# A change to a kernel

A Trainium2 kernel in raw Bass. Each change is traced through the code before it is run; then its result is given, and at the end why.

## The inputs

From the reference program:

~~~python
D_MODEL = 1024
BATCH = 1
SEQ = 256
DEPTH = 2
N_META = 16
EXPAND = 2
D_INNER = EXPAND * D_MODEL
BLOCK = 128
ROPE_THETA = 10000.0
EPS = 1e-6
NEG_INF = -1e30
MLA_HEADS = 8
MLA_Q_RANK = 384
MLA_KV_RANK = 256
MLA_NOPE = 128
MLA_ROPE = 64
MLA_QK = MLA_NOPE + MLA_ROPE
MLA_V = 128
MLA_WIDTH = MLA_HEADS * MLA_V
SWA_HEADS = 8
SWA_KV_HEADS = 2
SWA_REP = SWA_HEADS // SWA_KV_HEADS
SWA_HEAD_DIM = 128
SWA_WINDOW = 128
SWA_WIDTH = SWA_HEADS * SWA_HEAD_DIM
SWA_KV_WIDTH = SWA_KV_HEADS * SWA_HEAD_DIM
LRU_WIDTH = D_INNER
LRU_BLOCKS = 16
LRU_BLOCK_DIM = LRU_WIDTH // LRU_BLOCKS
LRU_C = 8.0
CONV_WIDTH = 4
CONV_PAD_LEFT = 2
CONV_PAD_RIGHT = 1
EVEN_SPLITS = (MLA_Q_RANK, MLA_KV_RANK, MLA_ROPE, SWA_WIDTH, SWA_KV_WIDTH, SWA_KV_WIDTH, D_INNER)
EVEN_IN = MLA_Q_RANK + MLA_KV_RANK + MLA_ROPE + SWA_WIDTH + 2 * SWA_KV_WIDTH + D_INNER
ODD_SPLITS = (LRU_WIDTH, D_INNER)
ODD_IN = LRU_WIDTH + D_INNER
N_EVEN = (DEPTH + 1) // 2
N_ODD = DEPTH // 2
CHUNK = 64
def setup_inputs(seed=0):
    out = dict(first_inputs(seed))
    for name, value in second_inputs(seed + 1).items():
        if name != "x":
            out[name + "_2"] = value
    return out
def setup_inputs(seed=0):
    import zlib
    import numpy as np
    out = dict(_drawn_inputs(seed))
    spreads = {}
    factors = {'norm_g': 7.154,
     'mla_g_q_lat': 8.0,
     'mla_g_kv_lat': 8.0,
     'mla_g_qn': 8.0,
     'mla_g_kn': 8.0,
     'swa_g_qn': 8.0,
     'swa_g_kn': 8.0,
     'swa_sink': 8.0,
     'lru_b_a': 64.0,
     'lru_b_x': 62.419,
     'lb_logits_2': 200.0,
     'hgrn_norm_2': 200.0,
     'lru_conv_b': 8.0,
     'ffn1_norm_2': 8.0,
     'ffn1_w_gate_2': 7.73,
     'ffn1_w_up_2': 7.203,
     'ffn1_w_down_2': 7.214,
     'mix_norm_2': 36.601,
     'pool_w_2': 5.001,
     'pool_scale_2': 51.553,
     'w_pool_proj_2': 4.983,
     'ffn2_norm_2': 8.0,
     'ffn2_w_gate_2': 7.696,
     'ffn2_w_up_2': 7.245,
     'ffn2_w_down_2': 7.247,
     'w_hgrn_proj_2': 3.05}
    for name, (base, spread) in spreads.items():
        noise = np.random.default_rng([zlib.crc32(name.encode()), seed]).standard_normal(out[name].shape)
        drawn = base * np.exp(spread * noise) if base else spread * noise
        out[name] = jnp.asarray(drawn.astype(out[name].dtype))
    for name, factor in factors.items():
        out[name] = (out[name] * factor).astype(out[name].dtype)
    return out
~~~

## The kernel

This version passes the check below. Parts that the changes do not touch are left out, as marked.

~~~python
from contextlib import ExitStack, contextmanager
import numpy as np
import concourse.bass as bass
from concourse import mybir
F32 = mybir.dt.float32
F32R = mybir.dt.float32r
U32 = mybir.dt.uint32
ALU = mybir.AluOpType
ACT = mybir.ActivationFunctionType
AX_X = mybir.AxisListType.X
P = 128
D = 1024
DC = D // P
N_META = 16
SEQ = 256
T1 = N_META + SEQ
T2 = SEQ
EPS = 1e-6
LAYERS = 2
NEVER = -1e30
RING = 6
RAW = 3
LEAD = 4
# ... lines 24 to 31 left out
MIX_SLABS = M_MIX + 2 * DC
LAYER_SLABS = 2 * FFN_SLABS + MIX_SLABS + 1
# ... lines 34 to 41 stand in the diff
    return (0, 8, 20, 32)[g]
def o_gate(g):
# ... lines 44 to 46 left out
O_SLABS = 56
LRU_SLABS = 8
WHOLE_SLABS = LRU_SLABS + 8
WHOLE = 4
O_RING = O_SLABS - WHOLE_SLABS
# ... lines 52 to 68 left out
def odd_place(kind, n, q=0):
# ... lines 70 to 74 left out
NH = 8
QK_SCALE = (192 ** -0.5, 128 ** -0.5)
ROWS = ((0, 96), (96, 96), (192, 80))
CONV = 4
C_N0, C_N1, C_CN, C_QN, C_QR, C_KN, C_KR, C_SQ, C_SK, C_SINK, C_CW, C_CB, C_BA, C_BX, C_LAM = (
    0, 8, 16, 21, 22, 23, 24, 25, 26, 27, 35, 99, 115, 147, 179)
# ... lines 81 to 92 left out
        self.eng, self.sem, self.base, self.k = eng, sem, 0, 0
    def up(self, ins):
        ins.then_inc(self.sem, 1)
        self.k += 1
    def wait(self):
        self.eng.wait_ge(self.sem, self.base + self.k)
    def step(self, ins):
        self.up(ins)
        self.wait()
# ... lines 102 to 108 left out
def f32(ap):
    return ap.bitcast(F32)
def program(nc, stream, x0, cols, rope, mats, band, levels, inv_count, out):
    slabs = stream.shape[0]
    ncols = cols.shape[1]
    with ExitStack() as ctx:
        def sb(name, shape, dt=F32):
            return ctx.enter_context(nc.sbuf_tensor(name, shape, dt))
        def sem(name):
            return ctx.enter_context(nc.semaphore(name))
        PS = ctx.enter_context(nc.psum_tensor("PS", [P, 8, 512], F32))
# ... lines 120 to 122 left out
        X = sb("X", [P, DC, T1])
        zf = sb("zf", [P, DC, T1])
        YH = sb("YH", [P, 16, T1], F32R)
        YL = sb("YL", [P, 16, T1], F32R)
        zH, zL = YH[:, 0:DC, :], YL[:, 0:DC, :]
        cH, cL = YH[:, DC:DC + 5, :], YL[:, DC:DC + 5, :]
        hH = sb("hH", [P, 2, T1], F32R)
        hL = sb("hL", [P, 2, T1], F32R)
        rs = sb("rs", [P, 3])
        diag = sb("diag", [P, 3 * 96])
        ident = sb("ident", [P, P])
        C = sb("C", [P, ncols])
        ones = sb("ones", [P, P])
        warm = sb("warm", [P, 2])
        lb = sb("lb", [P, 12, LAYERS, HEADS])
        sp = sb("sp", [P, 4, 32])
        rms = sb("rms", [P, 8])
        qscale = sb("qscale", [P, 2 * NH, 3])
# ... lines 141 to 147 stand in the diff
        def part(*dims):
            n = int(np.prod(dims))
# ... lines 150 to 157 left out
        QN, QR, KN, KR = part(NH, T1), part(4, T1), part(NH, T1), part(NH, T1)
        halves = part(2)
        QS, KS, G = part(NH, T1), part(2, T1), part(16, T1)
        PE_, SQPE, PER = part(T1), part(T1), part(T1)
        VM, VS = part(3, 1024), part(3, 256)
        at_xg = taken[0]
        XG, RT = part(2, 2, T1), part(2, T1)
        TAB = part(4, T1)
        swap64, swap128 = part(P), part(P)
        cf = G[:, 0:5, :]
        csq = zf
        usq = [zf[:, 3 * b:3 * b + 3, :] for b in range(2)]
        UR = zf[:, 6:8, :]
        ROT = [G[:, 12:14, :], G[:, 14:16, :]]
# ... lines 172 to 177 stand in the diff
        LA, LW, LI = part(2, 8, T1), part(2, 8, T1), part(2, 8, T1)
        GR, GS = part(2, 4, T2), part(4, T2)
# ... lines 180 to 197 left out
        hi_ready, lo_ready, w_used = sem("hi_ready"), sem("lo_ready"), sem("w_used")
        x_loaded, p_loaded, c_loaded, x_ready = sem("x_loaded"), sem("p_loaded"), sem("c_loaded"), sem("x_ready")
# ... lines 200 to 209 left out
        job_out, m_loaded = sem("job_out"), sem("m_loaded")
        csq_ready, css_done, cms_ready, croot_ready = sem("csq_ready"), sem("css_done"), sem("cms_ready"), sem("croot_ready")
# ... lines 212 to 218 stand in the diff
        whole_landed, whole_used = [sem(f"whole_landed{i}") for i in range(WHOLE)], sem("whole_used")
        tap_done, xc_ready, lru_done, lru_out = sem("tap_done"), sem("xc_ready"), sem("lru_done"), sem("lru_out")
# ... lines 221 to 252 left out
        def even(k):
            return Slab(0, 0).at(k)
        def odd(k):
            return Slab(0, 0).at(E_SLABS + k)
        def highs(s):
            return s.n + 1
# ... lines 259 to 267 stand in the diff
            return sum(kind != "mk" for kind, _ in UNITS[:i])
        block = ctx.enter_context(nc.Block())
        @block.sync
        def _(sp):
            sp.dma_start(X[:], x0).then_inc(x_loaded, 16)
            sp.dma_start(ident[:], mats[:, 2, :]).then_inc(p_loaded, 16)
            sp.dma_start(C[:], cols).then_inc(p_loaded, 16)
            for s in range(RAW):
                sp.dma_start(raw[:, s, :], stream[s]).then_inc(landed[s], 16)
            sp.dma_start(TAB[:], rope).then_inc(c_loaded, 16)
            for i, m in enumerate((swap64, swap128)):
                sp.dma_start(m, mats[:, i, :]).then_inc(c_loaded, 16)
# ... lines 280 to 286 stand in the diff
                    sp.wait_ge(lo_ready, turn * RAW + s - RAW + 1)
                    sp.dma_start(raw[:, s, :], stream[turn * RAW + s + WHOLE_SLABS]).then_inc(landed[s], 16)
            for n in range((slabs - WHOLE_SLABS) // RAW * RAW, slabs - WHOLE_SLABS):
                sp.wait_ge(lo_ready, n - RAW + 1)
                sp.dma_start(raw[:, n % RAW, :], stream[n + WHOLE_SLABS]).then_inc(landed[n % RAW], 16)
# ... lines 292 to 296 left out
        def _(pool):
            step = Count(pool, pool_step)
            pool.memset(ones[:], 1.0).then_inc(consts, 1)
            pool.memset(warm[:], 1.0).then_inc(warm_ready, 1)
            pool.memset(stat[:], 0.0).then_inc(consts, 1)
            pool.memset(qscale[:], 1.0).then_inc(consts, 1)
# ... lines 303 to 352 left out
        def _(act):
            step = Count(act, act_step)
            def split(s):
                act.wait_ge(landed[s.slot % RAW], (s.turn * (RING // RAW) + s.slot // RAW + 1) * 16)
                if not (isinstance(s.turn, int) and s.turn == 0):
                    act.wait_ge(w_used, s.n - RING + 1)
                act.activation(w_hi[:, s.slot, :], raw[:, s.slot % RAW, :], ACT.Copy).then_inc(hi_ready, 1)
# ... lines 360 to 379 left out
                def high(c):
                    act.wait_ge(x_ready, xr + c // 2 + 1)
                    act.activation(zH[:, c, 0:T2], X[:, c, XO:], ACT.Copy, scale=C[:, bass.ds(col + c, 1)]).then_inc(xhi_done, 1)
# ... lines 383 to 416 left out
            def mixer(lay, e):
# ... lines 418 to 466 left out
                def exps(j, m):
                    act.wait_ge(ps_ready, lay * 8 + j + 1)
                    ml, mr = tree(M, m)
                    if j:
                        act.wait_ge(lv_done, lay * 9 + j + 1)
                        act.activation(ml, tree(Sf, m)[0], ACT.Exp).then_inc(ex_ready, 1)
                    act.activation(mr, tree(Pf, m)[1], ACT.Exp).then_inc(ex_ready, 1)
# ... lines 474 to 493 left out
                act.wait_ge(w_used, base.at(M_PW).n + 1)
                for g in range(4):
                    ps = lay * C_LAYER + C2 + C_PS + g
                    last = act.activation(pH[:, g, :], PS[:, 6 + g // 2, (g % 2) * T2:(g % 2 + 1) * T2], ACT.Copy,
                                          scale=C[:, ps:ps + 1])
# ... lines 499 to 509 left out
                act.activation(dH, zf[:, 4:8, 0:T2], ACT.Copy).then_inc(ghi_ready, 1)
                for m in range(DC):
                    split(base.at(mix_p(m) + LEAD))
                    if m:
                        split(base.at(mix_o(m - 1) + LEAD))
# ... lines 515 to 533 stand in the diff
                elif kind == "mk":
                    last = act.activation(usq[b][:, 0:2, :], KN[:, pair, :], ACT.Square)
                elif kind == "mq":
# ... lines 537 to 539 left out
                else:
                    src, g = (KS[:, 0:2, :], C_SK) if kind == "sk" else (QS[:, pair, :], C_SQ)
# ... lines 542 to 544 left out
            def unit_root(i):
                if UNITS[i][0] in KEYS:
                    k = roots_before(i)
                    act.wait_ge(ums_ready, k + 1)
                    act.activation(UR, RT[:], ACT.Sqrt).then_inc(uroot_ready, 1)
            def even_layer():
                for i in range(5):
                    job(even(i), [(i, cf[:, i, :], P, T1)])
                act.wait_ge(job_out, 5)
                for c in range(5):
                    act.activation(csq[:, c, :], cf[:, c, :], ACT.Square).then_inc(csq_ready, 1)
                job(even(E_PE), [(5, PE_[:], P, T1)])
                for i in range(2):
# ... lines 558 to 600 stand in the diff
                    if n >= 2:
                        act.wait_ge(pv_done, n - 1)
                    act.activation(PT[b][0:96, 0:2, :], PS[0:96, 3:5, 0:T1], ACT.Copy)
# ... lines 604 to 619 stand in the diff
                        act.wait_ge(lb_d, 1)
                        act.activation(lb[:, 1], lb[:, 0], ACT.Exp).then_inc(lb_a, 1)
# ... lines 622 to 625 left out
            def odd_layer():
                def tap(g, r):
# ... lines 628 to 632 left out
                    act.wait_ge(w_used, s.n + 1)
                    w = C_CW + 32 + n
                    act.activation(XC[:, g % 2, r, :], PS[:, odd_bank("u", n), 0:T1], ACT.Identity, scale=C[:, w:w + 1],
                                   bias=C[:, C_CB + n:C_CB + n + 1]).then_inc(tap_done, 1)
# ... lines 637 to 679 left out
                def high(g, r):
                    n = 4 * g + r
                    act.wait_ge(oy_ready, n + 1)
                    act.activation(YH[:, 8 + n, 0:T2], GR[:, g % 2, r, :], ACT.Copy).then_inc(oyhi_ready, 1)
# ... lines 684 to 737 left out
        def _(dve):
            step = Count(dve, dve_step)
            def split(s):
                dve.wait_ge(hi_ready, highs(s))
                dve.tensor_tensor(w_lo[:, s.slot, :], raw[:, s.slot % RAW, :], f32(w_hi[:, s.slot, :]),
                                  ALU.subtract).then_inc(lo_ready, 1)
# ... lines 744 to 755 left out
                def low(c):
                    dve.wait_ge(zhi_ready, v * DC + c + 1)
                    dve.tensor_tensor(zL[:, c, 0:T], zf[:, c, 0:T], f32(zH[:, c, 0:T]), ALU.subtract).then_inc(zlo_ready, 1)
# ... lines 759 to 783 left out
                def low(c):
                    dve.wait_ge(xhi_done, e * DC + c + 1)
                    dve.scalar_tensor_tensor(zL[:, c, 0:T2], X[:, c, XO:], C[:, bass.ds(col + c, 1)], f32(zH[:, c, 0:T2]),
                                             ALU.mult, ALU.subtract).then_inc(xlo_done, 1)
# ... lines 788 to 835 left out
                def low(c):
                    v = (lay + 2) * DC + c + 1
                    dve.wait_ge(zhi_ready, v)
                    dve.tensor_tensor(nL[:, c, 0:T2], zf[:, c, 0:T2], f32(nH[:, c, 0:T2]), ALU.subtract).then_inc(zlo_ready, 1)
# ... lines 840 to 989 left out
            def even_layer():
                def c_norm():
                    dve.wait_ge(css_done, 2)
                    dve.tensor_scalar(RT[:, 0, :], PS[:, 0, 0:T1], 1.0 / 384, EPS, ALU.mult, ALU.add).then_inc(cms_ready, 1)
                    dve.tensor_scalar(RT[:, 1, :], PS[:, 1, 0:T1], 1.0 / 256, EPS, ALU.mult, ALU.add).then_inc(cms_ready, 1)
                def c_scale():
                    dve.wait_ge(croot_ready, 1)
                    step.step(dve.reciprocal(RT[:], RT[:]))
# ... lines 998 to 1026 stand in the diff
                    if kind in ("pe", "mq"):
                        dve.tensor_tensor(ROT[b][:, 0, :], PS[:, 2, 0:T1], TAB[:, 1, :], ALU.mult).then_inc(us_read, 1)
                        step.up(dve.tensor_tensor(XG[:, b, 0, :], XG[:, b, 0, :], TAB[:, 0, :], ALU.mult))
                    elif kind != "mk":
                        dve.tensor_tensor(ROT[b], PS[:, 2:4, 0:T1], TAB[:, 3:4, :].to_broadcast([P, 2, T1]), ALU.mult).then_inc(us_read, 1)
                        step.up(dve.tensor_tensor(XG[:, b], XG[:, b], TAB[:, 2:3, :].to_broadcast([P, 2, T1]), ALU.mult))
                def finish(i):
                    kind, j = UNITS[i]
                    b, pair = i % 2, slice(2 * j, 2 * j + 2)
                    if kind in KEYS:
                        dve.wait_ge(uroot_ready, roots_before(i) + 1)
# ... lines 1038 to 1042 left out
                    else:
# ... lines 1044 to 1048 left out
                        elif kind == "sq":
                            last = dve.tensor_tensor(QS[:, pair, :], ROT[b], XG[:, b], ALU.add)
                        else:
# ... lines 1052 to 1120 stand in the diff
                        middle_parts()
                    if k == 4:
                        last_parts()
                for c in range(0, DC, 2):
                    if c < DC - 2:
                        dve.wait_ge(sums_ready, c // 2 + 1)
                    else:
                        dve.wait_ge(w_used, even(E_SLABS - 1).n + 1)
# ... lines 1129 to 1149 left out
                    dve.scalar_tensor_tensor(GR[:, g % 2, r, :], GS[:, r, :], 1.0, PS[:, odd_bank("gate", n), 0:T2],
                                             ALU.add, ALU.mult).then_inc(gp_ready, 1)
# ... lines 1152 to 1164 left out
                def low(g, r):
                    n = 4 * g + r
                    dve.wait_ge(oyhi_ready, n + 1)
                    dve.tensor_tensor(YL[:, 8 + n, 0:T2], GR[:, g % 2, r, :], f32(YH[:, 8 + n, 0:T2]),
                                      ALU.subtract).then_inc(oylo_ready, 1)
# ... lines 1170 to 1220 left out
        def _(pe):
            def mm3(to, s, k, xh, xl, start, stop):
                wh, wl = w_hi[:, s.slot, k * P:(k + 1) * P], w_lo[:, s.slot, k * P:(k + 1) * P]
                pe.matmul(to, wh, xh, start=start, stop=False, skip_group_check=True)
                pe.matmul(to, wh, xl, start=False, stop=False, skip_group_check=True)
                return pe.matmul(to, wl, xh, start=False, stop=stop, skip_group_check=True)
# ... lines 1227 to 1241 left out
            def from_z(s, to, v=None, T=T2, xo=0):
                pe.wait_ge(lo_ready, s.n + 1)
                for k in range(DC):
                    if v is not None:
                        pe.wait_ge(zlo_ready, v * DC + k + 1)
                    last = mm3(to, s, k, zH[:, k, xo:xo + T], zL[:, k, xo:xo + T], k == 0, k == DC - 1)
                last.then_inc(w_used, 1)
                return last
            def down(s, xh, xl, first, last_one):
# ... lines 1251 to 1256 left out
                last.then_inc(w_used, 1)
# ... lines 1258 to 1260 left out
            def job(j, rows=P, width=T1):
                if j >= 4:
                    pe.wait_ge(job_out, j - 3)
                return PS[0:rows, 4 + j % 4, 0:width]
            def rows3(to, x, k, m0, m, s, at, width, start, stop):
                xh, xl = x[0][:, k, m0:m0 + m], x[1][:, k, m0:m0 + m]
                wh, wl = w_hi[:, s.slot, at:at + width], w_lo[:, s.slot, at:at + width]
                pe.matmul(to, xh, wh, start=start, stop=False, skip_group_check=True)
                pe.matmul(to, xh, wl, start=False, stop=False, skip_group_check=True)
                return pe.matmul(to, xl, wh, start=False, stop=stop, skip_group_check=True)
            def even_layer():
                for i in range(6):
                    from_z(even(i), job(i), 0 if i == 0 else None, T1)
                for c in range(5):
                    pe.wait_ge(csq_ready, c + 1)
# ... lines 1276 to 1318 stand in the diff
                    if i and UNITS[i - 1][0] == "mk":
                        pe.wait_ge(ums_ready, roots_before(i))
                    elif i:
                        pe.wait_ge(us_read, turns_before(i))
                    pe.wait_ge(usq_ready, i + 1)
                    if kind in ("mq", "sq"):
                        for a in range(2):
                            for t, (m0, m) in enumerate(ROWS):
                                to = PS[0:m, a, t:t + 1]
                                pe.matmul(to, usq[b][:, a, m0:m0 + m], ones[:, 0:1], start=True, stop=(kind == "sq"))
                                if kind == "mq":
# ... lines 1330 to 1363 stand in the diff
                    pe.wait_ge(p_ready, n + 1)
                    if n:
                        pe.wait_ge(pt_ready, n)
                    for kt, (k0, km) in enumerate(ROWS):
                        for t, (m0, m) in enumerate(ROWS):
                            last = pe.transpose(PS[0:km, 3 + kt, m0:m0 + m], SB[b][0:m, t, k0:k0 + km], ident[0:m, 0:m])
                    last.then_inc(t_done, 1)
# ... lines 1371 to 1402 stand in the diff
            def odd_layer():
# ... lines 1404 to 1443 left out
                        from_z(odd(o_gate(g) + r), tile("gate", n, 0, T2), None, T2, XO)
# ... lines 1445 to 1700 left out
    bias = np.where(seen, 0.0, NEVER).astype(np.float32)
    band = np.zeros((P, 3, T1), np.float32)
    for t, (m0, m) in enumerate(ROWS):
# ... lines 1704 to 1733 left out
~~~

## The check

Each version is built for the chip and then run in the instruction-level simulator with its race detector on. The run must end, and the outputs must be finite and agree with the reference within bounds. A version can fail by a data race, a semaphore race, a deadlock, NaN or inf, wrong values, a read of memory that it has not written, or a refusal by the build. The simulator fills memory that was never written with NaN and refuses most reads of bytes that still belong to an earlier tile.

## Change 1, to the kernel above

~~~diff
--- before.py
+++ after.py
@@ -34,8 +34,11 @@
 POOL_PAD = 16
 MIX_TILES = 28
 EARLY = 5
-E_C, E_PE, E_KS, E_QS, E_VS, E_Q, E_K, E_V, E_G, E_O = 0, 5, 6, 8, 16, 18, 24, 26, 28, 44
+E_C, E_PE, E_KS, E_QS, E_K, E_Q, E_V, E_VS, E_G, E_O = 0, 5, 6, 8, 16, 18, 24, 26, 28, 44
 E_SLABS = E_O + 16
+Q_ORDER = (4, 5, 0, 1, 2, 3)
+def even_source():
+    return list(range(E_K)) + [24, 25] + [18 + i for i in Q_ORDER] + [26, 27, 16, 17] + list(range(E_G, E_SLABS))
 GROUPS = 4
 LAST = GROUPS - 1
 def o_u(g):
@@ -141,7 +144,8 @@
         gain = sb("gain", [P, 1])
         fixed = sb("fixed", [P, 1])
         eps_col = fixed[:, 0:1]
-        stat = sb("stat", [P, 2, 3, 3])
+        stat = sb("stat", [P, 2, 4, 3])
+        nq, nsink = sb("nq", [P, NH, 3]), sb("nsink", [P, NH])
         sg, hf = zf[:, 0:2, 0:T2], zf[:, 2:4, 0:T2]
         work = sb("work", [P, 22464])
         taken = [0]
@@ -172,6 +176,7 @@
         zflat = zf[:, :, :].rearrange("p c t -> p (c t)")
         SB = [zflat[:, b * 3 * (T1 + 1):(b + 1) * 3 * (T1 + 1)].rearrange("p (a k) -> p a k", a=3) for b in range(2)]
         PT = [XG[:, :, :, :].rearrange("p a b t -> p (a b) t")[:, 0:3, :], TAB[:, 0:3, :]]
+        maskR, identR = [hH[:, 0, :], hH[:, 1, :], hL[:, 0, :]], hL[:, 1, 0:P]
         MASK = work[:, at_xg + 3 * T1:at_xg + 6 * T1].rearrange("p (a t) -> p a t", a=3)
         taken[0] = 0
         XC = part(2, 4, T1)
@@ -212,7 +217,7 @@
         cf_ready, chi_ready, clo_ready = sem("cf_ready"), sem("chi_ready"), sem("clo_ready")
         usq_ready, uss_done, ums_ready, uroot_ready, uout_ready = sem("usq_ready"), sem("uss_done"), sem("ums_ready"), sem("uroot_ready"), sem("uout_ready")
         us_read, qms_ready, qroot_ready = sem("us_read"), sem("qms_ready"), sem("qroot_ready")
-        silu_ready, s_done, nb_ready, e_done, p_ready = sem("silu_ready"), sem("s_done"), sem("nb_ready"), sem("e_done"), sem("p_ready")
+        ga_tanh, gate_ready, mr_ready, sink_done, s_done, nb_ready, e_done, p_ready = sem("ga_tanh"), sem("gate_ready"), sem("mr_ready"), sem("sink_done"), sem("s_done"), sem("nb_ready"), sem("e_done"), sem("p_ready")
         t_done, pt_ready, pv_done = sem("t_done"), sem("pt_ready"), sem("pv_done")
         y_ready, yhi_ready, ylo_ready = sem("y_ready"), sem("yhi_ready"), sem("ylo_ready")
         sp_d, sp_a = sem("sp_d"), sem("sp_a")
@@ -259,9 +264,13 @@
         RING_SOURCE, WHOLE_SOURCE = odd_source()
         def odd_bank(kind, n, q=0):
             return odd_place(kind, n, q)[0]
-        J_KS, J_QS, J_VS, J_Q, J_K, J_V, J_G, J_ODD = 6, 8, 16, 19, 31, 39, 45, 61
-        UNITS = [("pe", 0), ("sk", 0)] + [(kind, j) for j in range(4) for kind in ("mq", "mk", "sq")]
+        J_KS, J_QS, J_K, J_Q, J_V, J_VS, J_END = 6, 8, 16, 24, 36, 42, 45
+        EVEN_SOURCE = even_source()
+        UNITS = [("pe", 0), ("sk", 0)] + [(kind, j) for kind in ("sq", "mk", "mq") for j in range(4)]
+        UNIT_AT = (7, 9, 11, 12, 14, 16, 17, 18, 19, 20, 21, 22, 23, 24)
         KEYS = ("sk", "mk")
+        def y_slot(n):
+            return (n + NH) % (2 * NH)
         def roots_before(i):
             return sum(kind in KEYS for kind, _ in UNITS[:i])
         def turns_before(i):
@@ -280,7 +289,7 @@
             first = -(-(E_SLABS + O_RING) // RAW)
             for n in range(RAW, first * RAW):
                 sp.wait_ge(lo_ready, n - RAW + 1)
-                source = n if n < E_SLABS else E_SLABS + RING_SOURCE[n - E_SLABS] if n < E_SLABS + O_RING else n + WHOLE_SLABS
+                source = EVEN_SOURCE[n] if n < E_SLABS else E_SLABS + RING_SOURCE[n - E_SLABS] if n < E_SLABS + O_RING else n + WHOLE_SLABS
                 sp.dma_start(raw[:, n % RAW, :], stream[source]).then_inc(landed[n % RAW], 16)
             with sp.Fori(first, (slabs - WHOLE_SLABS) // RAW) as turn:
                 for s in range(RAW):
@@ -515,19 +524,19 @@
                     act.wait_ge(mf_ready, lay * DC + m + 1)
                     act.activation(hH[:, m % 2, 0:T2], hf[:, m % 2, :], ACT.Copy).then_inc(mhi_ready, 1)
                 split(base.at(mix_o(DC - 1) + LEAD))
-            def job(s, jobs, units=0):
+            def job(s, jobs):
                 split(s.at(LEAD))
                 act.wait_ge(w_used, s.n + 1)
-                if units:
-                    act.wait_ge(uout_ready, units)
                 for j, dst, rows, width in jobs:
                     act.activation(dst, PS[0:rows, 4 + j % 4, 0:width], ACT.Copy).then_inc(job_out, 1)
             def unit_squares(i):
                 kind, j = UNITS[i]
                 b, pair = i % 2, slice(2 * j, 2 * j + 2)
+                act.wait_ge(job_out, {"pe": 6, "sk": J_QS, "sq": J_QS + 2 * j + 2, "mk": J_K + 2 * j + 2, "mq": J_Q + 2 * j + 6}[kind])
                 if i >= 2:
                     act.wait_ge(uss_done, i - 1)
-                    act.wait_ge(uout_ready, i - 3 if UNITS[i - 2][0] == "mk" else i - 1)
+                    if kind != "mk":
+                        act.wait_ge(uout_ready, i - 1)
                 if kind == "pe":
                     act.activation(SQPE[0:64], PE_[0:64], ACT.Square)
                     last = act.activation(XG[:, b, 0, :], PE_[:], ACT.Copy, scale=C[:, C_KR:C_KR + 1])
@@ -558,43 +567,47 @@
                     job(even(E_KS + i), [(J_KS + i, KS[:, i, :], P, T1)])
                 act.wait_ge(cms_ready, 2)
                 act.activation(RT[:], RT[:], ACT.Sqrt).then_inc(croot_ready, 1)
+                def units_at(p):
+                    if p + 1 in UNIT_AT:
+                        unit_squares(UNIT_AT.index(p + 1))
+                    if p in UNIT_AT:
+                        unit_root(UNIT_AT.index(p))
+                units_at(E_KS)
+                units_at(E_KS + 1)
                 for i in range(8):
                     job(even(E_QS + i), [(J_QS + i, QS[:, i, :], P, T1)])
-                    if i == 1:
+                    units_at(E_QS + i)
+                    if i == 2:
                         for c in range(5):
                             act.wait_ge(cf_ready, c + 1)
                             act.activation(cH[:, c, :], cf[:, c, :], ACT.Copy).then_inc(chi_ready, 1)
-                split(even(E_VS + LEAD))
-                job(even(E_VS + 1), [(J_VS + t, VS[0:m, t, :], m, 256) for t, (_, m) in enumerate(ROWS)])
-                for i in range(6):
-                    job(even(E_Q + i), [(J_Q + a, QN[:, a, :] if a < 8 else QR[:, a - 8, :], P, T1) for a in (2 * i, 2 * i + 1)])
                 for i in range(2):
                     job(even(E_K + i), [(J_K + a, KN[:, a, :], P, T1) for a in range(4 * i, 4 * i + 4)])
+                    units_at(E_K + i)
+                for i, q in enumerate(Q_ORDER):
+                    job(even(E_Q + i), [(J_Q + 2 * i + a, QN[:, 2 * q + a, :] if q < 4 else QR[:, 2 * q + a - 8, :], P, T1) for a in range(2)])
+                    units_at(E_Q + i)
                 for i in range(2):
                     job(even(E_V + i), [(J_V + 3 * i + t, VM[0:m, t, 512 * i:512 * i + 512], m, 512) for t, (_, m) in enumerate(ROWS)])
-                act.wait_ge(job_out, J_G)
-                unit_squares(0)
-                for i in range(16):
-                    job(even(E_G + i), [(J_G + i, G[:, i, :], P, T1)], {12: 11, 14: 14}.get(i, 0))
-                    if i < len(UNITS):
-                        unit_root(i)
-                    if i + 1 < len(UNITS):
-                        unit_squares(i + 1)
-                act.wait_ge(job_out, J_ODD)
-                for c in range(4):
-                    act.activation(G[:, 4 * c:4 * c + 4, :], G[:, 4 * c:4 * c + 4, :], ACT.Silu).then_inc(silu_ready, 1)
+                    units_at(E_V + i)
+                split(even(E_VS + LEAD))
                 act.wait_ge(qms_ready, 1)
                 act.activation(qscale[:], qscale[:], ACT.Sqrt).then_inc(qroot_ready, 1)
+                job(even(E_VS + 1), [(J_VS + t, VS[0:m, t, :], m, 256) for t, (_, m) in enumerate(ROWS)])
                 def exps(n):
                     b, kind = n % 2, n // NH
-                    if kind == 0 and n >= 2:
+                    if n >= 2:
                         act.wait_ge(t_done, n - 1)
                     for t, (_, m) in enumerate(ROWS):
                         act.wait_ge(nb_ready, 3 * n + t + 1)
-                        src = PS[0:m, t, 0:T1] if kind == 0 else SB[b][0:m, t, :]
-                        dst = SB[b][0:m, t, 0:T1] if kind == 0 else SB[b][0:m, t, :]
-                        act.activation(dst, src, ACT.Exp, bias=stat[0:m, b, 1, t:t + 1], scale=qscale[0:m, n, t:t + 1] if kind == 0 else 1.0,
-                                       accum_out=stat[0:m, b, 2, t:t + 1]).then_inc(e_done, 1)
+                        act.activation(SB[b][0:m, t, 0:T1], PS[0:m, t, 0:T1], ACT.Exp, bias=stat[0:m, b, 1, t:t + 1],
+                                       scale=qscale[0:m, n, t:t + 1], accum_out=stat[0:m, b, 2, t:t + 1]).then_inc(e_done, 1)
+                    if kind:
+                        act.activation(stat[0:96, b, 3, :], stat[0:96, b, 1, :], ACT.Exp,
+                                       bias=C[0:96, C_SINK + n - NH:C_SINK + n - NH + 1]).then_inc(sink_done, 1)
+                def gate(n):
+                    act.wait_ge(w_used, even(E_G + n).n + 1)
+                    act.activation(G[:, n, :], PS[:, 7, 0:T1], ACT.Tanh, scale=0.5).then_inc(ga_tanh, 1)
                 def take_pt(n):
                     b = n % 2
                     act.wait_ge(t_done, n + 1)
@@ -604,16 +617,25 @@
                     act.activation(PT[b][0:80, 2, :], PS[0:80, 5, 0:T1], ACT.Copy).then_inc(pt_ready, 1)
                 def high(n):
                     act.wait_ge(y_ready, n + 1)
-                    act.activation(YH[:, n, :], G[:, n, :], ACT.Copy).then_inc(yhi_ready, 1)
-                for n in range(2 * NH + 3):
-                    if n < 2 * NH:
-                        exps(n)
-                    if 1 <= n <= 2 * NH:
-                        take_pt(n - 1)
-                    if n >= 3:
-                        high(n - 3)
+                    if n == NH:
+                        act.wait_ge(w_used, even(E_G + 15).n + 1)
+                    act.activation(YH[:, y_slot(n), :], G[:, n, :], ACT.Copy).then_inc(yhi_ready, 1)
+                for n in range(2 * NH):
+                    split(even(E_G + n + LEAD))
+                    exps(n)
+                    if n == 3:
+                        act.wait_ge(m_loaded, 16)
+                        for t in range(3):
+                            act.activation(maskR[t], MASK[:, t, :], ACT.Copy)
+                        act.activation(identR, ident[:], ACT.Copy).then_inc(mr_ready, 1)
+                    gate(n)
+                    take_pt(n)
+                    if 2 <= n < NH + 2:
+                        high(n - 2)
                 for k in range(16):
                     split(even(E_O + k + LEAD))
+                    if k < NH:
+                        high(NH + k)
                     if k == 1:
                         act.wait_ge(sp_d, 1)
                         act.activation(sp[:, 1], sp[:, 0], ACT.Exp, scale=-1.0).then_inc(sp_a, 1)
@@ -998,29 +1020,20 @@
                     for c in range(5):
                         dve.scalar_tensor_tensor(cf[:, c, :], cf[:, c, :], C[:, C_CN + c:C_CN + c + 1], RT[:, c // 3, :],
                                                  ALU.mult, ALU.mult).then_inc(cf_ready, 1)
-                for i in range(E_KS):
-                    split(even(i + LEAD))
-                split(even(E_KS + LEAD))
-                c_norm()
-                split(even(E_KS + 1 + LEAD))
-                c_scale()
-                for i in range(E_QS, E_G):
-                    split(even(i + LEAD))
-                    if i == E_QS + 1:
-                        for c in range(5):
-                            dve.wait_ge(chi_ready, c + 1)
-                            dve.tensor_tensor(cL[:, c, :], cf[:, c, :], f32(cH[:, c, :]), ALU.subtract).then_inc(clo_ready, 1)
                 def unit(i):
                     kind, j = UNITS[i]
                     b = i % 2
                     dve.wait_ge(uss_done, i + 1)
                     if kind in KEYS:
-                        k = roots_before(i)
-                        if k:
-                            dve.wait_ge(uroot_ready, k)
-                        dve.tensor_scalar(RT[:], PS[:, 0:2, 0:T1], 1.0 / (192 if kind[0] == "m" else 128), EPS,
-                                          ALU.mult, ALU.add).then_inc(ums_ready, 1)
-                    elif kind != "pe":
+                        if kind == "mk":
+                            dve.scalar_tensor_tensor(RT[:], PS[:, 0:2, 0:T1], 1.0 / 192, SQPE[:, None, :].to_broadcast([P, 2, T1]),
+                                                     ALU.mult, ALU.add).then_inc(ums_ready, 1)
+                        else:
+                            dve.wait_ge(cf_ready, 5)
+                            dve.tensor_scalar(RT[:], PS[:, 0:2, 0:T1], 1.0 / 128, EPS, ALU.mult, ALU.add).then_inc(ums_ready, 1)
+                    elif kind == "pe":
+                        step.step(dve.tensor_scalar(SQPE[:], PS[:, 0, 0:T1], 1.0 / 192, EPS, ALU.mult, ALU.add))
+                    else:
                         n = 2 * j if kind == "mq" else NH + 2 * j
                         dve.tensor_copy(qscale[0:96, n:n + 2, 0:2], PS[0:96, 0:2, 0:2])
                         dve.tensor_copy(qscale[0:80, n:n + 2, 2:3], PS[0:80, 0:2, 2:3])
@@ -1052,69 +1065,85 @@
                             step.step(dve.tensor_tensor(ROT[b], ROT[b], XG[:, b], ALU.add))
                             last = dve.tensor_tensor(KS[:], ROT[b], UR, ALU.mult)
                     last.then_inc(uout_ready, 1)
+                def units_at(p):
+                    if p - 1 in UNIT_AT:
+                        finish(UNIT_AT.index(p - 1))
+                    if p in UNIT_AT:
+                        unit(UNIT_AT.index(p))
+                for i in range(E_KS):
+                    split(even(i + LEAD))
                 step.up(dve.tensor_tensor(gain[:], C[:, C_QN:C_QN + 1], C[:, C_KN:C_KN + 1], ALU.mult))
+                split(even(E_KS + LEAD))
+                c_norm()
                 dve.wait_ge(c_loaded, 16 * 3)
                 dve.wait_ge(consts, 4)
-                for i in range(16):
-                    split(even(E_G + i + LEAD))
-                    if i < len(UNITS):
-                        unit(i)
-                    if 0 < i <= len(UNITS):
-                        finish(i - 1)
+                for p in range(E_KS + 1, E_VS):
+                    split(even(p + LEAD))
+                    if p == E_QS:
+                        c_scale()
+                    units_at(p)
+                    if p == E_QS + 3:
+                        for c in range(5):
+                            dve.wait_ge(chi_ready, c + 1)
+                            dve.tensor_tensor(cL[:, c, :], cf[:, c, :], f32(cH[:, c, :]), ALU.subtract).then_inc(clo_ready, 1)
+                split(even(E_VS + LEAD))
                 dve.wait_ge(uout_ready, len(UNITS))
                 step.up(dve.tensor_scalar(qscale[:, 0:NH], qscale[:, 0:NH], 1.0 / 192, EPS, ALU.mult, ALU.add))
                 dve.tensor_scalar(qscale[:, NH:], qscale[:, NH:], 1.0 / 128, EPS, ALU.mult, ALU.add).then_inc(qms_ready, 1)
+                split(even(E_VS + 1 + LEAD))
                 dve.wait_ge(qroot_ready, 1)
                 step.step(dve.reciprocal(qscale[:], qscale[:]))
+                step.up(dve.tensor_scalar(nsink[:], C[:, C_SINK:C_SINK + NH], -1.0, None, ALU.mult))
                 step.up(dve.tensor_scalar(qscale[:, 0:NH], qscale[:, 0:NH], QK_SCALE[0], None, ALU.mult))
                 step.step(dve.tensor_scalar(qscale[:, NH:], qscale[:, NH:], QK_SCALE[1], None, ALU.mult))
-                dve.wait_ge(m_loaded, 16)
+                step.step(dve.tensor_scalar(nq[:], qscale[:, NH:], -1.0, None, ALU.mult))
                 def shift(n):
-                    b, kind = n % 2, n // NH
-                    if kind:
-                        dve.wait_ge(t_done, n - 1)
-                        sink = C_SINK + n - NH
-                        step.up(dve.tensor_copy(SB[b][0:96, :, T1:T1 + 1], C[0:96, None, sink:sink + 1].to_broadcast([96, 3, 1])))
+                    b, kind, h = n % 2, n // NH, n % NH
                     for t, (_, m) in enumerate(ROWS):
                         dve.wait_ge(s_done, 3 * n + t + 1)
-                        src = PS[0:m, t, 0:T1]
+                        top = stat[0:m, b, 0, t:t + 1]
+                        step.step(dve.tensor_reduce(top, PS[0:m, t, 0:T1], AX_X, ALU.max))
                         if kind:
-                            step.step(dve.scalar_tensor_tensor(SB[b][0:m, t, 0:T1], src, qscale[0:m, n, t:t + 1], MASK[0:m, t, :],
-                                                               ALU.mult, ALU.add))
-                            src = SB[b][0:m, t, :]
-                        top = stat[0:m, b, 0, t:t + 1]
-                        step.step(dve.tensor_reduce(top, src, AX_X, ALU.max))
-                        if kind:
-                            last = dve.tensor_scalar(stat[0:m, b, 1, t:t + 1], top, -1.0, None, ALU.mult)
+                            last = dve.scalar_tensor_tensor(stat[0:m, b, 1, t:t + 1], top, nq[0:m, h, t:t + 1], nsink[0:m, h:h + 1],
+                                                            ALU.mult, ALU.min)
                         else:
                             last = dve.scalar_tensor_tensor(stat[0:m, b, 1, t:t + 1], top, -1.0, qscale[0:m, n, t:t + 1], ALU.mult, ALU.mult)
                         last.then_inc(nb_ready, 1)
                 def normalize(n):
-                    b = n % 2
+                    b, kind, h = n % 2, n // NH, n % NH
                     dve.wait_ge(e_done, 3 * n + 3)
+                    if kind:
+                        dve.wait_ge(sink_done, h + 1)
+                        step.step(dve.tensor_tensor(stat[0:96, b, 2, :], stat[0:96, b, 2, :], stat[0:96, b, 3, :], ALU.add))
                     step.up(dve.reciprocal(stat[0:96, b, 0, 0:2], stat[0:96, b, 2, 0:2]))
                     step.step(dve.reciprocal(stat[0:80, b, 0, 2:3], stat[0:80, b, 2, 2:3]))
                     for t, (_, m) in enumerate(ROWS):
                         last = dve.tensor_scalar(SB[b][0:m, t, 0:T1], SB[b][0:m, t, 0:T1], stat[0:m, b, 0, t:t + 1], None, ALU.mult)
                     last.then_inc(p_ready, 1)
+                def gate(n):
+                    dve.wait_ge(ga_tanh, n + 1)
+                    dve.scalar_tensor_tensor(G[:, n, :], G[:, n, :], 1.0, PS[:, 7, 0:T1], ALU.add, ALU.mult).then_inc(gate_ready, 1)
                 def gated(n):
                     dve.wait_ge(pv_done, n + 1)
-                    dve.wait_ge(silu_ready, n // 4 + 1)
-                    dve.tensor_tensor(G[:, n, :], PS[:, 6 + n % 2, 0:T1], G[:, n, :], ALU.mult).then_inc(y_ready, 1)
+                    dve.wait_ge(gate_ready, n + 1)
+                    dve.scalar_tensor_tensor(G[:, n, :], PS[:, 6, 0:T1], 0.5, G[:, n, :], ALU.mult, ALU.mult).then_inc(y_ready, 1)
                 def low(n):
                     dve.wait_ge(yhi_ready, n + 1)
-                    dve.tensor_tensor(YL[:, n, :], G[:, n, :], f32(YH[:, n, :]), ALU.subtract).then_inc(ylo_ready, 1)
-                for n in range(2 * NH + 4):
-                    if n < 2 * NH:
-                        shift(n)
-                    if 2 <= n < 2 * NH + 2:
-                        gated(n - 2)
-                    if n >= 4:
-                        low(n - 4)
-                    if n < 2 * NH:
-                        normalize(n)
+                    dve.tensor_tensor(YL[:, y_slot(n), :], G[:, n, :], f32(YH[:, y_slot(n), :]), ALU.subtract).then_inc(ylo_ready, 1)
+                for n in range(2 * NH):
+                    shift(n)
+                    split(even(E_G + n + LEAD))
+                    if n:
+                        gated(n - 1)
+                    normalize(n)
+                    gate(n)
+                    if 3 <= n < NH + 3:
+                        low(n - 3)
+                gated(2 * NH - 1)
                 for k in range(16):
                     split(even(E_O + k + LEAD))
+                    if k < NH:
+                        low(NH + k)
                     if k == 0:
                         first_parts()
                     if k == 2:
@@ -1276,43 +1305,6 @@
                     last = pe.matmul(PS[:, c // 3, 0:T1], ones[:], csq[:, c, :], start=(c in (0, 3)), stop=(c in (2, 4)))
                     if c in (2, 4):
                         last.then_inc(css_done, 1)
-                for i in range(2):
-                    from_z(even(E_KS + i), job(J_KS + i), None, T1)
-                for i in range(8):
-                    from_z(even(E_QS + i), job(J_QS + i), None, T1)
-                for i in range(2):
-                    s = even(E_VS + i)
-                    pe.wait_ge(lo_ready, s.n + 1)
-                    for t, (m0, m) in enumerate(ROWS):
-                        to = job(J_VS + t, m, 256)
-                        for c in range(4):
-                            last = rows3(to, (zH, zL), 4 * i + c, m0, m, s, c * 256, 256, i == 0 and c == 0, i == 1 and c == 3)
-                    last.then_inc(w_used, 1)
-                pe.wait_ge(clo_ready, 5)
-                for i in range(6):
-                    s = even(E_Q + i)
-                    pe.wait_ge(lo_ready, s.n + 1)
-                    for a in range(2):
-                        to = job(J_Q + 2 * i + a)
-                        for k in range(3):
-                            last = mm3(to, s, 3 * a + k, cH[:, k, :], cL[:, k, :], k == 0, k == 2)
-                    last.then_inc(w_used, 1)
-                for i in range(2):
-                    s = even(E_K + i)
-                    pe.wait_ge(lo_ready, s.n + 1)
-                    for a in range(4):
-                        to = job(J_K + 4 * i + a)
-                        for k in range(2):
-                            last = mm3(to, s, 2 * a + k, cH[:, 3 + k, :], cL[:, 3 + k, :], k == 0, k == 1)
-                    last.then_inc(w_used, 1)
-                for i in range(2):
-                    s = even(E_V + i)
-                    pe.wait_ge(lo_ready, s.n + 1)
-                    for t, (m0, m) in enumerate(ROWS):
-                        to = job(J_V + 3 * i + t, m, 512)
-                        for k in range(2):
-                            last = rows3(to, (cH, cL), 3 + k, m0, m, s, k * 512, 512, k == 0, k == 1)
-                    last.then_inc(w_used, 1)
                 def unit(i):
                     kind, j = UNITS[i]
                     b = i % 2
@@ -1330,34 +1322,79 @@
                                     pe.matmul(to, usq[b][:, 2, m0:m0 + m], halves[:, a:a + 1], start=False, stop=True)
                     elif kind in KEYS:
                         for a in range(2):
-                            more = SQPE[:] if kind == "mk" else None
-                            last = pe.matmul(PS[:, a, 0:T1], ones[:], usq[b][:, a, :], start=True, stop=more is None)
-                            if more is not None:
-                                last = pe.matmul(PS[:, a, 0:T1], ones[:], more, start=False, stop=True)
+                            last = pe.matmul(PS[:, a, 0:T1], ones[:], usq[b][:, a, :], start=True, stop=True)
+                    else:
+                        pe.matmul(PS[:, 0, 0:T1], ones[:], SQPE[:], start=True, stop=True)
                     if kind in ("pe", "mq"):
                         last = pe.matmul(PS[:, 2, 0:T1], swap64, XG[:, b, 0, :], start=True, stop=True)
                     elif kind != "mk":
                         for a in range(2):
                             last = pe.matmul(PS[:, 2 + a, 0:T1], swap128, XG[:, b, a, :], start=True, stop=True)
                     last.then_inc(uss_done, 1)
-                pe.wait_ge(c_loaded, 16 * 3)
-                for i in range(16):
-                    from_z(even(E_G + i), job(J_G + i), None, T1)
-                    if i < len(UNITS):
-                        unit(i)
+                def units_at(p):
+                    if p in UNIT_AT:
+                        unit(UNIT_AT.index(p))
+                for i in range(2):
+                    from_z(even(E_KS + i), job(J_KS + i), None, T1)
+                    if i == 0:
+                        pe.wait_ge(c_loaded, 16 * 3)
+                        pe.wait_ge(cms_ready, 2)
+                    units_at(E_KS + i)
+                for i in range(8):
+                    from_z(even(E_QS + i), job(J_QS + i), None, T1)
+                    units_at(E_QS + i)
+                pe.wait_ge(clo_ready, 5)
+                for i in range(2):
+                    s = even(E_K + i)
+                    pe.wait_ge(lo_ready, s.n + 1)
+                    for a in range(4):
+                        to = job(J_K + 4 * i + a)
+                        for k in range(2):
+                            last = mm3(to, s, 2 * a + k, cH[:, 3 + k, :], cL[:, 3 + k, :], k == 0, k == 1)
+                    last.then_inc(w_used, 1)
+                    units_at(E_K + i)
+                for i in range(6):
+                    s = even(E_Q + i)
+                    pe.wait_ge(lo_ready, s.n + 1)
+                    for a in range(2):
+                        to = job(J_Q + 2 * i + a)
+                        for k in range(3):
+                            last = mm3(to, s, 3 * a + k, cH[:, k, :], cL[:, k, :], k == 0, k == 2)
+                    last.then_inc(w_used, 1)
+                    units_at(E_Q + i)
+                for i in range(2):
+                    s = even(E_V + i)
+                    pe.wait_ge(lo_ready, s.n + 1)
+                    for t, (m0, m) in enumerate(ROWS):
+                        to = job(J_V + 3 * i + t, m, 512)
+                        for k in range(2):
+                            last = rows3(to, (cH, cL), 3 + k, m0, m, s, k * 512, 512, k == 0, k == 1)
+                    last.then_inc(w_used, 1)
+                    units_at(E_V + i)
+                for i in range(2):
+                    s = even(E_VS + i)
+                    pe.wait_ge(lo_ready, s.n + 1)
+                    for t, (m0, m) in enumerate(ROWS):
+                        to = job(J_VS + t, m, 256)
+                        for c in range(4):
+                            last = rows3(to, (zH, zL), 4 * i + c, m0, m, s, c * 256, 256, i == 0 and c == 0, i == 1 and c == 3)
+                    last.then_inc(w_used, 1)
                 pe.wait_ge(uout_ready, len(UNITS))
-                pe.wait_ge(job_out, J_ODD)
+                pe.wait_ge(job_out, J_END)
                 def scores(n):
                     kind, h = n // NH, n % NH
+                    if n == NH:
+                        pe.wait_ge(mr_ready, 1)
                     for t, (m0, m) in enumerate(ROWS):
                         if n:
-                            pe.wait_ge(nb_ready if n > NH else e_done, 3 * (n - 1) + t + 1)
+                            pe.wait_ge(e_done, 3 * (n - 1) + t + 1)
                         to = PS[0:m, t, 0:T1]
                         if kind == 0:
                             pe.matmul(to, QN[:, h, m0:m0 + m], KN[:, h, :], start=True, stop=False)
                             last = pe.matmul(to, QR[:, h // 2, m0:m0 + m], KR[:, h, :], start=False, stop=True)
                         else:
-                            last = pe.matmul(to, QS[:, h, m0:m0 + m], KS[:, h // 4, :], start=True, stop=True)
+                            pe.matmul(to, QS[:, h, m0:m0 + m], KS[:, h // 4, :], start=True, stop=False)
+                            last = pe.matmul(to, identR[:, 0:m], maskR[t], start=False, stop=True)
                         last.then_inc(s_done, 1)
                 def turned(n):
                     b = n % 2
@@ -1371,32 +1408,34 @@
                 def values(n):
                     b, kind, h = n % 2, n // NH, n % NH
                     pe.wait_ge(pt_ready, n + 1)
-                    if n >= 2:
-                        pe.wait_ge(y_ready, n - 1)
+                    if n:
+                        pe.wait_ge(y_ready, n)
                     for kt, (k0, km) in enumerate(ROWS):
                         v = VM[0:km, kt, h * P:(h + 1) * P] if kind == 0 else VS[0:km, kt, (h // 4) * P:(h // 4 + 1) * P]
-                        last = pe.matmul(PS[:, 6 + b, 0:T1], v, PT[b][0:km, kt, :], start=(kt == 0), stop=(kt == 2))
+                        last = pe.matmul(PS[:, 6, 0:T1], v, PT[b][0:km, kt, :], start=(kt == 0), stop=(kt == 2))
                     last.then_inc(pv_done, 1)
-                for n in range(2 * NH + 2):
-                    if n < 2 * NH:
-                        scores(n)
-                    if 1 <= n <= 2 * NH:
-                        turned(n - 1)
-                    if n >= 2:
-                        values(n - 2)
+                for n in range(2 * NH):
+                    scores(n)
+                    if n:
+                        values(n - 1)
+                        pe.wait_ge(gate_ready, n)
+                    from_z(even(E_G + n), PS[:, 7, 0:T1], None, T1)
+                    turned(n)
                 for k in range(16):
                     s = even(E_O + k)
                     pe.wait_ge(lo_ready, s.n + 1)
                     pe.wait_ge(ylo_ready, k + 1)
-                    for m in range(DC):
+                    for m in (0, 1, 2, 3, 4, 5, 7, 6) if k == 0 else range(DC):
                         if k == 0:
                             if m == 0:
-                                pe.wait_ge(nb_ready, 3 * 2 * NH)
+                                pe.wait_ge(e_done, 3 * 2 * NH)
                             elif m == 3:
-                                pe.wait_ge(pt_ready, 2 * NH)
-                            elif m >= 6:
-                                pe.wait_ge(y_ready, 2 * NH + m - 7)
-                        last = mm3(PS[:, m, 0:T1], s, m, YH[:, k, :], YL[:, k, :], k == 0, k == 15)
+                                values(2 * NH - 1)
+                            elif m == 7:
+                                pe.wait_ge(gate_ready, 2 * NH)
+                            elif m == 6:
+                                pe.wait_ge(y_ready, 2 * NH)
+                        last = mm3(PS[:, m, 0:T1], s, m, YH[:, y_slot(k), :], YL[:, y_slot(k), :], k == 0, k == 15)
                         if k == 15 and m in (1, 3, 5):
                             last.then_inc(sums_ready, 1)
                     last.then_inc(w_used, 1)
~~~

### Trace

1. Hunks in order.
   - Constants: slab order becomes K 16, Q 18, V 24, VS 26; `Q_ORDER` and `even_source` are new.
   - Buffers: `stat` grows to [P,2,4,3]; `nq`, `nsink` are new; `maskR`/`identR` alias `hH`/`hL`.
   - Semaphores: `silu_ready` goes; `ga_tanh`, `gate_ready`, `mr_ready`, `sink_done` come.
   - `UNITS` is reordered with `UNIT_AT`; `y_slot` is new; SP loads by `EVEN_SOURCE`.
   - ACT: units move among the projections; exps, sink, gate, `high` change.
   - DVE: `unit`, `shift`, `normalize`, `gate`, `gated`, `low` change.
   - PE: units interleave; the mask is added by matmul; values use bank 6, gates bank 7; output order changes.

2. Slab order. Old places were VS 16, Q 18, K 24, V 26. `even_source` gives 24,25 at 16,17; 22,23,18..21 at 18..23; 26,27 at 24,25; 16,17 at 26,27. Job copies use `2*q+a-8`, so q=4 gives QR 0,1 and q=5 gives QR 2,3; q=0..3 gives QN pairs. Names, jobs and sources agree.

3. Are unit inputs ready? Units run at 7, 9, 11, 12, 14, 16, then mk 17..20 and mq 21..24. ACT squares are issued at p-1. The sk unit needs `job_out` 8, complete at p=7. sq1 at p=11 needs 12, and jobs 8..11 give 12. sq3 at p=15 needs 16. mk0 needs 18, with 20 issued at p=16. mq0 at p=20 needs 24+6=30, which jobs 24..29 supply; mq3 at p=23 needs 36. No count is beyond what was issued.

4. PSUM in units. Unit 0 writes bank 0, which `c_norm` read; `pe.wait_ge(cms_ready, 2)` closes that. Unit i then waits `us_read` or, after mk, `ums_ready` at `roots_before(i)`; for unit 7 that is 2, sk and mk0. Before mq0, banks 2 and 3 are last read by sq3, covered by unit 6's `us_read` wait. Jobs stay in banks 4..7.

5. Removed wait `uroot_ready` before DVE rewrites RT. DVE runs `finish(i-1)` at p before `unit(i)`, also where gaps occur (finish at 8, 10, 12, 13, 15, 17). `finish` waits `uroot_ready, roots_before(i) + 1`, so ACT has read RT. UR's readers precede the `ums_ready` that lets ACT rewrite UR; VectorE is FIFO, as the Trainium skill's PSUM page states, and an op starts after the pipe empties, as its VectorE page states. For sk, `dve.wait_ge(cf_ready, 5)` covers the c_scale readers of RT.

6. The dropped `uout_ready` for mk: mk writes only `usq[b]`, and `uss_done, i - 1` covers its PE readers. mq0 (i=10) waits uout 9, past unit 4, the last user of XG[0]. This holds.

7. SQPE. DVE rewrites it as sum/192+EPS after `uss_done` 1, with `step.step`; mk adds it on every partition, as `ones` spreads the sum. Does PE's new read of all 128 rows in unit 0 follow whatever fills rows 64..127? ACT writes 0:64 only, and DVE's `consts` 4 wait comes after `c_norm`. The filling line and PE's own `consts` wait are left out. This stays a risk, not a finding.

8. Hand-over to attention. ACT: split 30, wait `qms_ready`, sqrt, then split 31 in the VS job. DVE: split 30, `uout_ready` 14 (finish(13) at p=25), qms, split 31, `qroot_ready`. DVE's split 31 needs ACT's, which comes after qroot and, beyond earlier work, needs only qms. There is no cycle.

9. Attention loop n=0: scores; DVE shift; ACT exps; PE gate slab 28 into bank 7; ACT tanh; DVE normalize then gate; turned; take_pt. n=1: scores wait e_done 1..3, `values(0)` waits pt_ready 1 and y_ready... the guard reads `if n`, so `values(0)` has no y wait, and it writes bank 6. DVE `gated(0)` waits pv_done 1; then gate_ready 1 frees bank 7. Middle n=8: mask is due; ACT made it at n=3, and PE waits `mr_ready`. Last n=15: split 47, gate slab 43, turned(15). `values(m)` needs `y_ready` m, from gated(m-1) one trip earlier. High(n-2) and low(n-3) lag correctly for slots 8..15. No engine waits on a later trip.

10. Buffers in the loop. SB[b] is rewritten after `t_done, n - 1`; PT[b] after `pv_done, n - 1`. stat[b,1] is rewritten only after normalize(n-2) waited for e_done and `sink_done`. Bank 7 goes PE, ACT (`w_used`), DVE (`ga_tanh`), PE (`gate_ready`). Bank t goes PE, DVE, ACT (`nb_ready`), PE (`e_done`). No two engines meet in a bank.

11. Arithmetic. Bias is min(-max·q, -sink), and the sink term is exp(bias+sink), added to the row sum. Rows 80..95 of the bias's column 2 hold the memset zeros, so the sink terms there are finite. Mask -1e30 is added before a positive scale and still vanishes; band rows not set are zero. The gate is (tanh(g/2)+1)·g·0.5, which is silu. `nq` and `nsink` are waited by the later `step.step`.

12. Operand legality. `identR[:, 0:m]` and `maskR[t]` are both F32R and written by ACT Copy like `hH`; widths 96/80 and 272 fit. MASK starts 3·T1 into XG, behind PT[0]. The line loading it is left out, but ACT waits `m_loaded`.

13. YH halves. n<8 uses slots 8..15, where cH sat until slab 25; PE has used those. n≥8 uses slots 0..7, zH, read by gates; `act.wait_ge(w_used, even(E_G + 15).n + 1)` closes that, and `low` follows `yhi_ready`. At the end, k=15 now reads slot 7 while X pairs 0..2 are released. Any early zH write for c=0..5 touches slots 0..5, read in k=8..13; slots 6,7 need the last pair, behind the final `w_used`. Closed.

14. Output start. PE k=0 waits e_done 48, then m=3 runs `values(15)` (pt_ready 16, y_ready 15), then m=7 waits gate_ready 16 and m=6 y_ready 16. DVE `gated(15)` precedes its O loop and needs pv_done 16, which PE reaches with slab 44 split in trip 12. ACT split 50 needs w_used 45, which is O slab 0, needing none of the later splits. `ylo_ready` 9 comes from DVE k=0. It runs through.

15. The tensors' sizes grow by 24+96+32=152 bytes per partition. The named large tensors come near the limit, but `ncols`, HEADS and other sizes are left out, so the total cannot be formed. This is a second risk.

16. No fault follows from printed lines. The riskiest new access is PE's reading of slot 7 and the zH slots reused by `y_slot`, closed by the `w_used` waits; the unseen SQPE fill and the space total remain. The forecast is that the version passes.

Verdict before the run: it passes the check (chance of passing: 69 in 100).

### Result

The version passed the check. It also gave the right result on a Trainium2 chip.

## Why change 1 passed

A near version failed with a data race:

~~~text
RaceCondition: Single-core race (core 0)
READ(work) without proper synchronization with prior op WRITE(work) which is Activation instruction #52, but this READ is only synchronized with Activation instructions through #51.
Prior Instruction I-505 : ACT Activation wait:S[w_used]>=10 out=[dt.float32@work_set+7890:[[22464, 128], [1, 272]]] in=[dt.float32@PS_set+2560:[[4096, 128], [1, 272]], 0, 1, 0] func=ActivationFunctionType.Copy  update:S[job_out]++1
Current Instruction I-515 : ACT Activation wait:S[uout_ready]>=1 out=[dt.float32@zf_set:[[2176, 128], [1, 544]]] in=[dt.float32@work_set+7618:[[22464, 128], [1, 544]], 0, 1, 0] func=ActivationFunctionType.Square 
~~~

From that version to this one:

~~~diff
--- before.py
+++ after.py
@@ -533,4 +533,5 @@
                 kind, j = UNITS[i]
                 b, pair = i % 2, slice(2 * j, 2 * j + 2)
+                act.wait_ge(job_out, {"pe": 6, "sk": J_QS, "sq": J_QS + 2 * j + 2, "mk": J_K + 2 * j + 2, "mq": J_Q + 2 * j + 6}[kind])
                 if i >= 2:
                     act.wait_ge(uss_done, i - 1)
~~~

The risky point is ACT reading, in `unit_squares`, a tile that ACT itself has just copied from PSUM. The passing kernel let all units follow one `act.wait_ge(job_out, J_G)`. Change 1 removes it and spreads the units among the projections, with a wait in each unit instead: `act.wait_ge(job_out, {...}[kind])`.

The near version lacks only that line. Its message names the pair. I-505 waits `w_used` >= 10, reads bank 5 and writes 272 elements at 7890: job 9, slab 9, `QS[:, 1, :]`. I-515 waits `uout_ready` >= 1 and squares 544 elements from 7618, that is 7618 to 8161, into `usq[0]`: unit 2, the first `sq`. The second half of its input is I-505's output. Nothing ordered that read after write #52; the message says it was synchronized only through #51. In this version unit 2 waits for `J_QS + 2`, which is 10 copies and includes job 9.

The rule comes from the message: issue order on ACT does not make an earlier ACT write readable. The VectorE skill page reports stale reads on silicon for consecutive same-engine pairs with no semaphore between, a ScalarE one included, and says that one intervening DVE op removes them; here three ACT instructions stand between I-505 and I-515. The near version on a chip: not run.

The trace in hindsight. The forecast was right. Step 3 decided it: it recounts the new `job_out` thresholds correctly (8, 12, 16, 18, 30, 36). It closes on "No count is beyond what was issued", which excludes a hang, and never says that these waits also order ACT's reads behind ACT's own copies. Step 16 then names slot 7 and the `zH` reuse as riskiest; the near version broke at the `QS` read.

Step 5 is false in "an op starts after the pipe empties": the VectorE page says that a next op that is not held starts earlier, and that the drain is no visibility fence.

Steps 7 and 15 rested on left-out lines, the filling of SQPE rows 64 to 127 and the space total. The passing run settles both for the check.

To carry over. When one wait ahead of a whole phase is replaced by interleaving that phase with its producers, check that each consumer waits on a completion count covering its own inputs, even where producer and consumer are both on ACT.
